# A change to a kernel

A Trainium2 kernel in raw Bass. Each change is traced through the code before it is run; then its result is given, and at the end why.

## The inputs

From the reference program:

~~~python
D_MODEL = 1024
BATCH = 1
SEQ = 512
DEPTH = 1
CHUNK = 64
HEAD_DIM = 64
RWKV_HEADS = 8
D_RWKV = RWKV_HEADS * HEAD_DIM
DECAY_LORA = 64
ICLR_LORA = 64
DECAY_SCALE = 0.606531
GN_EPS = 64e-5
ATT_HEADS = 8
D_ATT = ATT_HEADS * HEAD_DIM
IDX_HEADS = 8
IDX_DIM = 64
TOPK_MAX = 256
Q_BLOCK = 128
NORM_EPS = 1e-6
N_RWKV_COLS = 3 * D_RWKV + DECAY_LORA + ICLR_LORA + D_RWKV
N_DSA_COLS = 3 * D_ATT + D_ATT + IDX_HEADS * IDX_DIM + IDX_DIM + IDX_HEADS
N_MERGE_COLS = 2 * D_MODEL
N_IN = N_RWKV_COLS + N_DSA_COLS + N_MERGE_COLS
RWKV_SPLITS = (D_RWKV, 2 * D_RWKV, 3 * D_RWKV, 3 * D_RWKV + DECAY_LORA,
               3 * D_RWKV + DECAY_LORA + ICLR_LORA)
DSA_SPLITS = (D_ATT, 2 * D_ATT, 3 * D_ATT, 4 * D_ATT,
              4 * D_ATT + IDX_HEADS * IDX_DIM,
              4 * D_ATT + IDX_HEADS * IDX_DIM + IDX_DIM)
_first_inputs = first_inputs
_narrow_inputs = first_inputs
GRID_W = 64
CTX_LEN = 256
D_MIX = D_MODEL
CONV_CH = D_MIX // 2
CONV_WIDTH = 31
def setup_inputs(seed=0):
    out = dict(first_inputs(seed))
    for name, value in second_inputs(seed + 1).items():
        if name != "x":
            out[name + "_2"] = value
    for name, value in third_inputs(seed + 2).items():
        if name != "x":
            out[name + "_3"] = value
    return out
def setup_inputs(seed=0):
    import zlib
    import numpy as np
    out = dict(_drawn_inputs(seed))
    spreads = {}
    factors = {'q_gain': 5.89,
     'k_gain': 7.6,
     'b_mod_2': 2.92,
     'norm_mix_g_2': 8.0,
     'conv_b_2': 7.84,
     'conv_ln_g_2': 8.0,
     'conv_ln_b_2': 8.0,
     'rpb_2': 8.0,
     'norm_ffn_g_2': 6.184}
    for name, (base, spread) in spreads.items():
        noise = np.random.default_rng([zlib.crc32(name.encode()), seed]).standard_normal(out[name].shape)
        drawn = base * np.exp(spread * noise) if base else spread * noise
        out[name] = jnp.asarray(drawn.astype(out[name].dtype))
    for name, factor in factors.items():
        out[name] = (out[name] * factor).astype(out[name].dtype)
    return out
~~~

## The kernel

This version passes the check below. Parts that the changes do not touch are left out, as marked.

~~~python
from contextlib import ExitStack, nullcontext
import numpy as np
import concourse.bass as bass
from concourse import mybir
F32 = mybir.dt.float32
ALU = mybir.AluOpType
ACT = mybir.ActivationFunctionType
AXX = mybir.AxisListType.X
MUL, ADD, SUB, MAX, MIN = ALU.mult, ALU.add, ALU.subtract, ALU.max, ALU.min
P = 128
T = 512
D = 1024
KD = D // P
TB = T // P
L = 256
# ... lines 16 to 92 left out
        self.nc, self.ctx, self.A, self.plan = nc, ctx, arrays, plan
# ... lines 94 to 96 left out
        self.hT = sb("hT", [P, KD, T])
# ... lines 98 to 103 left out
        self.mstage = sb("modulation_rows", [P, 4, P])
# ... lines 105 to 213 left out
def blocks(w, c0, c1):
    kt = w.shape[0] // P
    width = min(SLOT // kt, 512)
    out = []
    for c in range(c0, c1, width):
        n = min(width, c1 - c)
        out.append(([(w[:, c:c + n].rearrange("(k p) c -> p k c", p=P), 0, n)], kt, n))
    return out
# ... lines 222 to 229 left out
def packed(A, i, parts=1):
# ... lines 231 to 246 left out
def activation_sum(ch, n, source=None):
# ... lines 248 to 252 left out
def activation_sums(ch, source=None):
# ... lines 254 to 256 left out
def seven_tiles(ch, tiles, b, natural, dst, before=None, plain_first=False):
# ... lines 258 to 266 left out
    def add(*steps, after_copy=False):
        def part(v, dve, ps, sig):
            if after_copy:
                v.after(by_act, copied)
            for out, x, op in steps:
                got = ps.rearrange("p (m t) -> p m t", m=2)
                v(dve.tensor_tensor(out, x, got, op), sig if out is steps[-1][0] else None)
        return part
# ... lines 275 to 281 left out
def seven_into_stream(ch, tiles, b, n, source, room, gains=None):
# ... lines 283 to 314 left out
def norm_beside_seven(norm, beside, summed=True):
# ... lines 316 to 322 left out
    beside.add(5, scalar=squares(6, norm.square(0), norm.square(1)), vector=None)
    beside.add(6, scalar=squares(7, norm.square(2), norm.square(3)), vector=norm.gather(1))
    beside.add(7, vector=seq(norm.gather(2), norm.gather(3)))
    beside.add(12, scalar=squares(13, norm.square(4), norm.square(5), norm.square_quarter(0)))
    beside.add(12, vector=seq(norm.gather(4), norm.gather(5)))
# ... lines 328 to 337 left out
def project(ch, nblocks, tiles, ahead=None, extra_sync=None, vector_first=None, vector_after=None, scalar_after=None,
            banks=BANKS, tensor_beside={}, vector_beside={}, scalar_beside={}, norm=None, normed_from=0, order=None, split=None,
            joined=None, early=None):
# ... lines 341 to 505 left out
    ch.used = first + nblocks
def weave(main, side):
    out = []
    for i in range(max(len(main), len(side))):
        out += [x[i] for x in (main, side) if i < len(x)]
    return out
# ... lines 512 to 538 left out
def turn_beside_choice(ch, band, i, m):
    dst, bias, first = band
    n = dst.shape[2]
    def part(a, act, ps, sig):
        for g in range(4):
            a(act.activation(dst[:, g, :], ps[:, 32 * g + first:32 * g + first + n], ACT.Identity, bias=bias[:, g:g + 1]),
              sig if g == 3 else None)
    return (None, "X", m, ch.mstage[:, i, :], T, (part, None))
def copy_to(out):
    return (lambda a, act, ps, sig: a(act.copy(out, ps), sig), None)
def act_to(out, func, **kw):
    return (lambda a, act, ps, sig: a(act.activation(out, ps, func, **kw), sig), None)
def inverse_root(a, act, out, src, scale, eps, done):
    a(act.activation(out, src, ACT.Ln, bias=eps, scale=scale))
    a(act.activation(out, out, ACT.Exp, scale=-0.5), done)
# ... lines 554 to 557 left out
class Norm:
    def __init__(self, ch, src, dst, ntok, gain, shift, bank, sq, room, tag="", order=None, banded=False):
        self.order, self.banded = order or list(range(src.shape[1])), banded
        self.ch, self.src, self.dst, self.n, self.gain, self.bias = ch, src, dst, ntok, gain, shift
# ... lines 562 to 578 left out
    def sum(self, pe):
# ... lines 580 to 603 left out
    def warm(self, a, act):
        a(act.activation(self.ch.sm[:, 188:189], self.ch.eps[:, 3:4], ACT.Ln, bias=self.ch.eps[:, 2:3]))
    def root(self, a, act):
        a.after(self.sums, 1)
        inverse_root(a, act, self.rstd, self.bank, 1.0 / (P * self.kt), self.ch.eps[:, 0:1], self.rooted)
    def add_shift(self, a, act):
# ... lines 610 to 615 left out
    def scale(self, v, dve):
# ... lines 617 to 625 left out
class ChainedNorm:
    def __init__(self, ch, gain, gain2, sq, order):
        self.ch, self.order, self.kt, self.sq = ch, order, KD, sq
# ... lines 629 to 632 left out
        self.rows = sq[0:2, 0, :]
# ... lines 634 to 641 left out
    def warm(self, a, act):
# ... lines 643 to 649 left out
    def sum(self, k):
# ... lines 651 to 670 left out
    def root(self, a, act):
# ... lines 672 to 675 left out
    def add_shift(self, a, act):
# ... lines 677 to 693 left out
    def spread(self, pe):
        pe.wait_ge(self.inverted.sem, self.inverted.at(1))
        for room, r in ((self.both_rooms, self.r2), (self.first_room, self.r1)):
            for i in range(4):
                ins = pe.matmul(room[:, i * P:(i + 1) * P], r[:, i:i + 1].to_broadcast([P, P]), self.ch.m("ident"),
                                start=True, stop=True)
            ins.then_inc(self.spread_out.sem, 1)
        self.spread_out.total += 2
    def scale(self, v, dve):
# ... lines 703 to 714 left out
def seq(*parts):
    def run(*engine):
        for part in parts:
            part(*engine)
    return run
# ... lines 720 to 722 left out
    def add(self, where, tensor=None, scalar=None, vector=None):
        place = int(np.floor(where))
        for parts, key, part in ((self.tensor, where, tensor), (self.scalar, place, scalar),
                                 (self.vector, place, vector)):
            if part:
                parts[key] = seq(parts[key], part) if key in parts else part
    def project(self, ch, nblocks, tiles, **options):
        project(ch, nblocks, tiles, tensor_beside=self.tensor, scalar_beside=self.scalar,
                vector_beside=self.vector, **options)
def beside_stream(norm, n0=0):
# ... lines 733 to 745 left out
def block1_start(ch, block):
    nc, A, ps = ch.nc, ch.A, ch.ps
    got_vec, got_masks, got_rest = ch.counters("vectors_loaded", "masks_loaded", "other_masks_loaded")
    got_x = ch.counters("x_loaded0", "x_loaded1")
    blank, zeroed, conditions, squares, gathered, sums, rooted, rows, staged, turned, ready = ch.counters(
        "rows_blank", "conditions_zeroed", "conditions_ready", "norm_squares", "norm_gathered", "norm_sums", "norm_root", "ada_rows",
        "rows_staged", "rows_turned", "h_ready")
    sq, rstd = ch.slot(4, 2), ch.slot(6)[:, 0, :]
    ada = (0, 1, 4, 5)
    for n, b in enumerate(ada):
        ch.free_at[b] = (rows.sem, rows.at(n + 1))
# ... lines 757 to 768 left out
    def modulation(pe, n):
# ... lines 770 to 772 left out
        for k in range(KD):
            if k == KD // 2:
                ch.block_wait(pe, ada[n])
# ... lines 776 to 780 left out
    def turn(pe, n):
        pe.wait_ge(staged.sem, staged.at(n + 1))
        pe.transpose(ps[:, 6 + n % 2, 0:P], ch.mstage[:, n, :], ch.m("ident")).then_inc(turned.sem, 1)
# ... lines 784 to 815 left out
    def _(act):
# ... lines 817 to 828 left out
        for n in range(4):
            a.after(rows, n + 1)
            a(act.copy(ch.mstage[:, n, :], ps[:, 4 + n % 2, 0:P]), staged)
    @block.vector
    def _(dve):
        v = Line(dve, ch.S["vector_step"])
        v(dve.memset(ch.mstage[:, :, :], 0.0), blank)
        v(dve.memset(ch.csil[:, :, :], 0.0))
        for i, e in enumerate((1e-6, 64e-5, 0.0, 1.0, 1e-30)):
# ... lines 838 to 844 left out
        for k in range(4):
            v(dve.tensor_tensor(ch.hT[:, k, :], ch.xT[:, k, :], rstd, MUL))
        for n, first in enumerate(ADA_ORDER):
            if n == 2:
                for k in range(4, KD):
                    v(dve.tensor_tensor(ch.hT[:, k, :], ch.xT[:, k, :], rstd, MUL))
# ... lines 851 to 856 left out
            else:
                for k in range(i, i + 4):
                    v(dve.tensor_scalar(ch.hT[:, k, :], ch.hT[:, k, :], ch.sm[:, 24 + k:25 + k], ch.mod1[:, k:k + 1],
# ... lines 860 to 865 left out
def block1_rwkv_projection(ch):
# ... lines 867 to 869 left out
    for dst, first, b in outs:
        group = []
        for j in range(1 if first == 12 else 4):
            t4 = tmp[:, (sum(map(len, groups)) + j) % 4, :]
            one_mu, mu = ch.sm[:, 32 + first + j:33 + first + j], ch.v("mu", first + j)
            def part_a(a, act, ps, sig, t4=t4, one_mu=one_mu):
                a(act.activation(t4, ps, ACT.Identity, scale=one_mu, bias=ch.eps[:, 2:3]), sig)
# ... lines 877 to 879 left out
            group.append((b, "T", j * P, ch.hT, T, (part_a, part_v)))
        groups.append(group)
    bands = bands2(ch, 0, 5)
    def rows(i, b):
        return (b, "M", 0, None, T, copy_to(ch.mstage[:, i % 4, :]))
    def turned(i, at):
        return turn_rows(ch, bands[i], i, at)
# ... lines 887 to 890 left out
    beside = Beside()
# ... lines 892 to 894 left out
        beside.project(ch, 16, woven, banks=4, ahead=1, extra_sync=load, joined=block, early=early)
def rwkv_prepare(ch, beside, k_at, r_at, g_at):
# ... lines 897 to 900 left out
    before, cum, inverse = ch.slot(8), ch.slot(5), ch.slot(10)
# ... lines 902 to 938 left out
    def sigmoids(first):
        def part(a, act):
            for j in (first, first + 1):
                for i, (out, bias) in enumerate(((before, "w0"), (key, "a0"))):
                    a.after(products, 2 * j + i + 1)
                    a(act.activation(out[:, j, :], ps[:, 4 + 2 * (j - first) + i, :], ACT.Sigmoid, bias=ch.v(bias, j)),
                      lora_out)
        return part
    def key_roots(a, act):
# ... lines 948 to 950 left out
        a(act.activation(kka, kka, ACT.Exp, scale=-0.5), roots)
    def exponents(a, act):
        a.after(cml_ready, 1)
        a(act.activation(inverse, cum, ACT.Exp, scale=-1.0), exps)
# ... lines 955 to 1001 left out
def rwkv_within_chunks(ch):
# ... lines 1003 to 1007 left out
    place = {h: q for q, h in enumerate(order)}
# ... lines 1009 to 1025 left out
    with nullcontext(ch.block) as block:
        @block.tensor
        def _(pe):
# ... lines 1029 to 1031 left out
            def turn_rows():
                i = next(rows_left, None)
                if i is None:
# ... lines 1035 to 1172 left out
def rwkv_chain(ch):
# ... lines 1174 to 1230 left out
    beside = Beside()
    beside.add(-1, seq(key_values(0), write_state(0), key_values(1)), None, update)
    places = [-0.5, -0.25, 0.25, 0.5, 1.0, 1.25, 1.75, 1.75, 2.25, 2.25, 2.75, 2.75, 3]
    for c in range(1, 8):
        beside.add(places[2 * c - 2], read_state(c))
        if c < 7:
            beside.add(places[2 * c - 1], write_state(c) if c == 6 else seq(write_state(c), key_values(c + 1)))
    tiles = [(0, "N", s * P, ch.hT, T, copy_to(v_keys[:, s, :])) for s in range(4)]
    beside.project(ch, 1, tiles, banks=2, ahead=4)
def rwkv_output(ch):
# ... lines 1241 to 1251 left out
    def pair_grams(j):
        def part(pe):
            for i, key in enumerate((bT, kdT)):
# ... lines 1255 to 1267 left out
    def pair_output(j):
        def part(pe):
# ... lines 1270 to 1278 left out
            for s in range(4):
                cols = slice(s * P, (s + 1) * P)
                for i, rows_of in enumerate((u, vN)):
# ... lines 1282 to 1330 left out
    def take_roots(a, act):
        for j in range(4):
            a.after(sums, 5 + j)
            a(act.activation(sq[j], ps[:, B0 + j, :], ACT.Ln, bias=ch.eps[:, 1:2], scale=1.0 / HD))
        for j in range(4):
            a(act.activation(sq[j], sq[j], ACT.Exp, scale=-0.5), roots)
        a(act.activation(gate, gate, ACT.Silu), roots)
    beside = Beside()
# ... lines 1339 to 1343 left out
    beside.add(4, seq(*[mean(j) for j in range(4)]), None, centre)
    beside.add(4.5, None, square)
    beside.add(4.5, seq(*[square_mean(j) for j in range(4)]), take_roots, finish)
    tiles = [(3 * b, "T", j * P, ch.hT, T, copy_to(dst[:, j, :])) for b, dst in ((0, q), (1, k)) for j in range(4)]
    beside.project(ch, 4, tiles, banks=2, ahead=1)
def head_norm(ch, beside, places, tiles, mask, width, bank, sq, rt, eps_col=0):
# ... lines 1350 to 1365 left out
    def root(i):
        def part(a, act):
# ... lines 1368 to 1370 left out
            a(act.activation(rt[:, i % 4, :], ps[:, bank + i % 2, :], ACT.Sqrt, bias=ch.eps[:, eps_col:eps_col + 1],
                             scale=1.0 / width), roots)
        return part
    def scale(i):
# ... lines 1375 to 1381 left out
    for i, n in enumerate(places[:len(tiles)]):
        beside.add(n, total(i), root(i), scale(i))
        if i + 1 < len(tiles):
            beside.add(n, None, square(i + 1))
class Attention:
    def __init__(self, ch, units, scale, bank, width, room, sinks=False):
        self.ch, self.units, self.scale, self.sinks = ch, units, scale, sinks
# ... lines 1389 to 1401 left out
        self.turns = self.N + 5
        self.group, g = [], 0
        for u in units:
            self.group.append(g)
            g += u["close"] is not None
# ... lines 1407 to 1411 left out
    def score(self, pe, i):
        if i < self.N:
            u = self.units[i]
            if i >= 2:
                pe.wait_ge(self.softened.sem, self.softened.at(i - 1))
                if self.units[i - 2]["plain"]:
                    pe.wait_ge(self.plain_scaled.sem, self.plain_scaled.at(i - 1))
            for k, c0 in u["keys"]:
                n = k.shape[-1] if len(k.shape) == 2 else k.shape[-1] * k.shape[-2]
                ins = pe.matmul(self.score_banks(i)[:, c0:c0 + n], u["q"], k, start=True, stop=True)
            ins.then_inc(self.scores.sem, 1)
            self.scores.total += 1
    def tensor(self, i):
        def part(pe):
            if i == 0:
                self.score(pe, 0)
            self.score(pe, i + 1)
# ... lines 1429 to 1438 left out
            if 3 <= i < self.N + 3:
# ... lines 1440 to 1444 left out
                for t, val in enumerate(vs):
# ... lines 1446 to 1450 left out
    def vector(self, i):
        def part(v, dve):
            if i < self.N:
# ... lines 1454 to 1460 left out
                for n, (b, c0, w) in enumerate(u["biases"]):
                    v(dve.scalar_tensor_tensor(s[:, c0:c0 + w], both[:, c0:c0 + w], self.sign * self.scale, b, MUL,
# ... lines 1463 to 1479 left out
            if i >= 5 and self.units[i - 5]["close"] is not None:
# ... lines 1481 to 1483 left out
    def scale_plain(self, a, act, i):
        if i < self.N and self.units[i]["plain"]:
# ... lines 1486 to 1488 left out
            for c0, w in self.units[i]["plain"]:
                a(act.mul(self.S[i % 3][:, c0:c0 + w], self.score_banks(i)[:, c0:c0 + w],
                          self.sign * self.scale), self.plain_scaled)
    def scalar(self, i):
        def part(a, act):
# ... lines 1494 to 1501 left out
            if i < self.N:
# ... lines 1503 to 1506 left out
                a(act.activation(s, s, ACT.Exp, bias=stat[:, 1:2], scale=self.sign, accum_out=stat[:, 2:3]), self.expd)
            self.scale_plain(a, act, i + 1)
        return part
    def spread(self, beside, places, first=0):
        for n, i in enumerate(range(first, self.turns)):
            beside.add(places[min(n, len(places) - 1)], self.tensor(i), self.scalar(i), self.vector(i))
class PairAttention:
    def __init__(self, ch, pairs, scale, bank, rooms, cols, lag=2, between={}, sets=1):
        self.ch, self.pairs, self.scale, self.bank, self.sets = ch, pairs, scale, bank, sets
# ... lines 1516 to 1525 left out
        self.turns = self.N + lag + 3
        self.group, g = [], 0
        for u in pairs:
            self.group.append(g)
            g += u["close"] is not None
# ... lines 1531 to 1534 left out
    def score(self, pe, i):
        if i < self.N:
            u = self.pairs[i]
            if i >= self.sets:
                pe.wait_ge(self.softened.sem, self.softened.at(2 * (i + 1 - self.sets)))
            for c0, k0, n in u["keys"]:
                for a in range(2):
                    ins = pe.matmul(self.scored(i, a)[:, c0:c0 + n], u["q"][a], u["k"][a][:, k0:k0 + n], start=True,
                                    stop=True)
            ins.then_inc(self.scores.sem, 1)
            self.scores.total += 1
# ... lines 1546 to 1567 left out
                                    stop=t == n - 1)
            if part == parts - 1:
                ins.then_inc(self.summed.sem, 1)
                self.summed.total += 1
    def tensor(self, i):
# ... lines 1573 to 1580 stand in the diff
            self.values(pe, j - 1, 0, parts)
            self.turn(pe, j, 1)
            if parts == 2:
                self.values(pe, j - 1, 1, parts)
        return part
    def vector(self, i):
        def part(v, dve):
            if i < self.N:
# ... lines 1589 to 1592 left out
                for a in range(2):
# ... lines 1594 to 1597 left out
                    v(dve.tensor_tensor_reduce(S, got, b, -self.scale, 3e38, ADD, MIN, self.st[:, 2 * (i % 3) + a, 1:2]),
# ... lines 1599 to 1609 left out
            if c >= 0 and self.pairs[c]["close"] is not None:
# ... lines 1611 to 1613 left out
    def scalar(self, i, between=None):
        def part(line, act):
            for a in range(2):
# ... lines 1617 to 1622 left out
                    line(act.copy(self.pT[2 * (j % 2) + a][:, 0:n], self.turned_to(a)[:, 0:n]), self.copied)
                if i < self.N:
                    x, stat = self.S[2 * (i % self.depth) + a][:, 0:self.pairs[i]["cols"]], self.st[:, 2 * (i % 3) + a, :]
                    line.after(self.softened, 2 * i + a + 1)
                    line(act.activation(x, x, ACT.Exp, bias=stat[:, 1:2], scale=-1.0, accum_out=stat[:, 2:3]), self.expd)
# ... lines 1628 to 1634 stand in the diff
            beside.add(max(np.ceil(where) - 1, -1) if i < len(places) else where, vector=self.vector(i))
def halves(n0, n1):
    return [n + h for n in range(n0, n1) for h in (-0.5, 0)]
def dsa_projection(ch):
    iq, ik = ch.slot(5), ch.slot(6)
# ... lines 1640 to 1654 left out
    tiles = [(0, "T", j * P, ch.hT, T, copy_to(iq[:, j, :])) for j in range(4)]
    keyed = (keys_and_weights, None)
    tiles += [(1, "T", 0, ch.hT, T, keyed)]
    tiles, n = modulated(ch, tiles, 2, bands2(ch, 5, 10))
    beside = Beside()
    weights_at = next(i for i, t in enumerate(tiles) if t[5] == keyed)
# ... lines 1661 to 1664 left out
    beside.project(ch, n, tiles, banks=6)
def dsa_scores(ch):
    ps = ch.ps
    iq, ik, score = ch.slot(5), ch.slot(6), ch.slot(8)
# ... lines 1669 to 1672 left out
    def tensor(pe):
        for i, (s, h) in enumerate(units):
# ... lines 1675 to 1680 left out
    def scalar(a, act):
        for i, (s, h) in enumerate(units):
# ... lines 1683 to 1686 left out
            a(act.activation(rel[:, i % 4, 0:n], ps[:, 4 + i % 4, 0:n], ACT.Relu, scale=HD ** -0.5), relus)
    def row(s):
        def part(v, dve):
            for h in range(8):
# ... lines 1691 to 1694 left out
                if h == 0:
                    v(dve.tensor_scalar(score[:, s, 0:n], rel[:, i % 4, 0:n], w, None, MUL), added)
                else:
                    v(dve.scalar_tensor_tensor(score[:, s, 0:n], rel[:, i % 4, 0:n], w, score[:, s, 0:n], MUL, ADD),
                      added)
        return part
    return tensor, scalar, seq(*[row(s) for s in range(1, 4)])
def dsa_select(ch):
    score, bias = ch.slot(8), ch.slot(7)
    best = ch.sm[:, 152:160]
    def run(v, dve):
        v(dve.tensor_copy(bias[:, 0, 0:P], ch.m("adm")))
        for s in range(1, 4):
            n = P * (s + 1)
            row = score[:, s, 0:n]
# ... lines 1710 to 1715 left out
def dsa_attention(ch, tiles):
    q, k, v, gate, bias, out = (ch.slot(9), ch.slot(10), ch.slot(4), ch.slot(3), ch.slot(7), ch.slot(11))
    pairs, both = [], (slice(0, 64), slice(64, 128))
    for j in range(4):
        for s in range(4):
            n = P * (s + 1)
            def close(line, dve, ps, sig, j=j):
                line(dve.tensor_tensor(out[:, j, :], ps, gate[:, j, :], MUL), sig)
            pairs.append(dict(
                q=[q[rows, j, s * P:(s + 1) * P] for rows in both], k=[k[rows, j, 0:n] for rows in both], keys=[(0, 0, n)],
                bias=[bias[:, s, 0:n]] * 2, biased=n, cols=n,
                v=[[v[:, t, (2 * j + a) * HD:(2 * j + a + 1) * HD] for t in range(s + 1)] for a in range(2)],
# ... lines 1728 to 1734 stand in the diff
    block1_rwkv_projection(ch)
    rwkv_within_chunks(ch)
    rwkv_chain(ch)
    rwkv_output(ch)
    dsa_projection(ch)
# ... lines 1740 to 1750 stand in the diff
    tiles = []
    for b in range(2):
        for j in range(4):
            def part(v, dve, ps, sig, n=4 * b + j):
                v(dve.tensor_tensor(merged[:, n, :], ps, ga[:, n, :], MUL), sig)
            tiles.append((b, "T", j * P, y, T, (None, part)))
# ... lines 1757 to 1759 left out
    tiles, beside, opened = [], Beside(), ch.counter("f_sigmoids")
    ch.counter("h_sums")
    beside.add(-1, vector=seq(weight_sum(ch, own - 4, 0), weight_sum(ch, own - 4, 1), activation_sum(ch, 0), activation_sum(ch, 1),
                              weight_sum(ch, own - 4, 2), activation_sum(ch, 2), weight_sum(ch, own - 4, 3), activation_sum(ch, 3)))
    for b in range(2):
        dst = quarters(gb[:, 4 * b:4 * b + 4, :])
        seven_tiles(ch, tiles, b, False, dst, plain_first=b == 0)
        for n, quarter in ([(1, 0), (4, 3), (5, 1), (6, 2)] if b == 0 else quarters_done(b)):
            beside.add(7 * b + n, scalar=silu_quarter(ch, dst[quarter], 6 * b + n, ACT.Sigmoid, opened))
    tiles = [t[0:3] + (ch.hT,) + t[4:] for t in tiles]
# ... lines 1770 to 1778 left out
            tiles.append((2 + b, "T", j * P, yb, T, (None, part)))
    beside.project(ch, 4, tiles)
    tiles = []
# ... lines 1782 to 1784 left out
    norm = Norm(ch, ch.xT, ch.hT, T, [ch.sm[:, 24 + i:25 + i] for i in range(8)],
                [ch.mod2[:, i, 0:1] for i in range(8)], 7, ch.slot(0), ch.slot(10), order=STREAM_DONE, banded=True)
    context = Norm(ch, ctxT, hcT, L, [ch.sm[:, 32 + i:33 + i] for i in range(8)],
                   [ch.mod2[:, i, 1:2] for i in range(8)], 6, ch.slot(3), ch.slot(4), "context_")
    aux = ch.counter("aux_loaded")
    beside = Beside()
# ... lines 1791 to 1795 left out
    def context_squares(a, act):
        a.after(aux, 16)
        seq(*[context.square(k) for k in range(8)])(a, act)
    context_gathers = seq(*[context.gather(k) for k in range(1, 7)])
    beside.add(-1, vector=seq(activation_sums(ch, merged), block2_gains(ch)))
    for n in range(4):
# ... lines 1802 to 1808 stand in the diff
    w, m = A["w_in"], blocks(A["w_mod_2"], 0, 6144)
    ada = [packed(A, i, 2) for i in (0, 1, 4, 5)] + [blocks(A["w_ada"], c, c + 512)[0] for c in (2048, 2560)]
    lora, k, r = [packed(A, i) for i in (2, 3, 6)]
    v, g = [blocks(w, c0, c1)[0] for c0, c1 in ((1024, 1536), (1664, 2176))]
# ... lines 1813 to 1819 stand in the diff
    def part(v, dve):
        for o, j, c, g in ((24, 8, 0, "norm_mix_g_2"), (32, 8, 1, "norm_mix_g_2"), (40, 32, 0, "norm_ffn_g_2")):
            v(dve.scalar_tensor_tensor(ch.sm[:, o:o + 8], ch.mod2[:, j:j + 8, c], 1.0, ch.v(g, 0, 8), ADD, MUL))
    return part
def conv_taps(ch, vpad, y, j):
    def run(v, dve):
# ... lines 1826 to 1834 left out
def conv_norm(ch, y, sq, room, bank):
    ps = ch.ps
    mean, rstd = room[:, 0, :], room[:, 1, :]
    sums, centred, squares, root, made = ch.counters("cn_sums", "cn_centred", "cn_squares", "cn_root", "cn_made")
# ... lines 1839 to 1856 left out
    def scale(v, dve):
        v.after(root, 1)
# ... lines 1859 to 1864 left out
    def take_root(a, act):
        a.after(sums, 2)
        inverse_root(a, act, rstd, ps[:, bank, :], 1.0 / 512, ch.eps[:, 0:1], root)
    def finish(a, act):
        for j in range(4):
            a.after(centred, 5 + j)
            a(act.activation(y[:, j, :], sq[:, j, :], ACT.Silu, bias=ch.v("conv_ln_b_2", j),
                             scale=ch.v("conv_ln_g_2", j)), made)
    return (total, square_total), (square, take_root, finish), (centre, scale)
# ... lines 1874 to 1889 left out
def neighbourhood_attention(ch, block, finish_convolution):
# ... lines 1891 to 1894 left out
    def load(sp):
        softened = att.softened
# ... lines 1897 to 1903 left out
    for j in range(4):
        def close(line, dve, ps, sig, j=j):
            line(dve.tensor_copy(by_token(out[:, j, :]), by_band(ps)), sig)
        for s, (group, near) in enumerate(((0, v[0:2]), (1, shifted[0:2]), (3, shifted[1:3]), (4, v[2:4]))):
# ... lines 1908 to 1917 left out
    ch.free_at[block] = (multiplied.sem, multiplied.at(2))
# ... lines 1919 to 1930 left out
            a(act.copy(v[4 + s], ch.ps[:, 7 - s, :]), there)
        return part
    def context_there(pe):
        pe.wait_ge(there.sem, there.at(2))
    between = {i: context_products(i // 2, i % 2) for i in range(4)}
    between[4] = context_there
    att = PairAttention(ch, pairs, HD ** -0.5, 0, [ch.hT[:, :, :].rearrange("p k t -> p (k t)"), ch.spare[:, :]], T,
                        lag=3, between=between, sets=2)
    beside = Beside()
    for i in range(att.turns):
        beside.add(-1, att.tensor(i), att.scalar(i, finish_convolution if i == 0 else None), att.vector(i))
        if 1 <= i < 3:
            beside.add(-1, scalar=context_copy(i - 1))
    beside.project(ch, 0, [], extra_sync=load)
def value_tiles(ch):
    v = ch.slot(3, 2)
    return ([v[:, t, :] for t in range(6)],
            [v[:, 6, :], v[:, 7, :], ch.slot(1, 2).rearrange("p a t -> p (a t)")[:, 3072:3584]])
def block2_mixer(ch, norm):
# ... lines 1950 to 1963 left out
    tiles = [(0, "T", j * P, hcT, L, copy_to(k[:, j, T:T + L])) for j in range(4)]
# ... lines 1965 to 1967 left out
    for j in range(4):
        tiles.append((1, "T", j * P, ch.hT, T, copy_to(a_[:, j, :])))
        def part_a(a, act, ps, sig, j=j):
            a(act.activation(sig_g[:, j, :], ps, ACT.Sigmoid), sig)
        def part_v(v_, dve, ps, sig, j=j):
            v_(dve.tensor_tensor(by_token(vpad[:, j, 15:15 + T]), by_band(a_[:, j, :]), by_band(sig_g[:, j, :]), MUL), sig)
        tiles.append((2, "T", j * P, ch.hT, T, (part_a, part_v)))
    tiles += [(0, "T", j * P, ch.hT, T, copy_to(k[:, j, 0:T])) for j in range(4)]
    tiles += [(3, "T", j * P, ch.hT, T, copy_to(q[:, j, :])) for j in range(4)]
# ... lines 1977 to 1984 left out
    tiles += [(4, "N", s * P, ch.hT, T, (take_values(s), None)) for s in range(4)]
    (total, square_total), (square, take_root, finish), (centre, scale) = conv_norm(ch, y, ch.slot(5), ch.slot(6), 7)
    vector_beside = {5 + 2 * j: conv_taps(ch, vpad, y, j) for j in range(4)}
    project(ch, 5, tiles, banks=7, vector_first=clear_ends,
            vector_after=seq(clear_context_bias(ch, norm), scale_table(ch, 0), scale_table(ch, 1), centre, scale), norm=norm,
# ... lines 1990 to 1992 left out
    both, tiles, out = ch.slot(7, 2), [], ch.used
    for b in range(2):
        seven_into_stream(ch, tiles, b, 4 * b, both, ch.slot(3)[:, b, :], [ch.mod2[:, 16 + n, 0:1] for n in range(8)])
    norm = Norm(ch, ch.xT, None, T, None, None, 7, ch.slot(4), ch.slot(5), order=STREAM_DONE)
# ... lines 1997 to 2015 left out
    beside = Beside()
    norm_beside_seven(norm, beside, summed=False)
    first_sums = [activation_sum(ch, n, both) for n in (0, 1)] + [weight_sum(ch, out, n) for n in (0, 1)]
    last_sums = [x for n in (2, 3) for x in (activation_sum(ch, n, both), weight_sum(ch, out, n))]
    beside.add(-1, scalar=warm_root, vector=seq(*first_sums, *last_sums))
# ... lines 2021 to 2024 left out
    beside.add(5, vector=seq(weigh, gain_pairs))
    with nullcontext(ch.block) as block:
        beside.project(ch, 2, tiles, banks=6, ahead=RING + 1, extra_sync=load)
        ch.keep_parts(ch.ring[:, 3, :], [ch.spare[:, 0:2048], ch.spare[:, 2048:4096]])
        rows = route(ch, norm, block, len(tiles))
        return experts(ch, block, *rows)
def router_views(ch):
    row = ch.mstage[:, :, :].rearrange("p a c -> p (a c)")
# ... lines 2033 to 2035 left out
def affinity_views(ch):
    row = ch.mstage[:, :, :].rearrange("p a c -> p (a c)")
# ... lines 2038 to 2040 left out
def route(ch, norm, block, ntiles):
# ... lines 2042 to 2047 left out
    logit, root = ch.slot(4)[:, 3, :], norm.rstd[0:2, :]
# ... lines 2049 to 2054 left out
    (quarter_logits, quarters_taken, logits, roots, roots_turned, inverted, turned, copied, softmax_steps, expd, aff_turned,
     spread, taken, chosen, chosen_turned, marked, counted) = ch.counters(
# ... lines 2057 to 2066 left out
    def _(pe):
# ... lines 2068 to 2093 left out
        for s in range(4):
            ins = pe.transpose(ps[:, 0, 2 * s:2 * s + 2], root[:, s * P:(s + 1) * P], ch.m("ident")[0:2, 0:2])
# ... lines 2096 to 2106 left out
        ins.then_inc(spread.sem, 1)
# ... lines 2108 to 2121 left out
        for sig, n in ((quarter_logits, 1), (turned, 8), (logits, 1), (roots_turned, 1), (aff_turned, 1), (spread, 1),
# ... lines 2123 to 2125 left out
    def _(act):
        a = Line(act, ch.S["scalar_step"])
        def copy_rows(n):
            a.after(turned, n + 1)
            a(act.activation(hN[:, n // 2, (n % 2) * 512:(n % 2 + 1) * 512], ps[:, 2 + n % 3, :], ACT.Identity,
                             scale=rstd[:, n // 2:n // 2 + 1], bias=ch.eps[:, 2:3]), copied)
        a.after(norm.sums, 1)
        a(act.activation(root, norm.bank[0:2, :], ACT.Sqrt, bias=ch.eps[0:2, 0:1], scale=1.0 / D), roots)
# ... lines 2134 to 2140 left out
        a.after(spread, 1)
# ... lines 2142 to 2171 left out
def experts(ch, block, rows_there, gains_there):
# ... lines 2173 to 2175 left out
    oh = ch.mstage[:, 2:4, :].rearrange("p a c -> p (a c)").rearrange("p (s c) -> p s c", c=CAP)
# ... lines 2177 to 2181 left out
    rows = ch.slot(4)[:, 1, :]
# ... lines 2183 to 2187 left out
    norm = ChainedNorm(ch, ch.v("norm_final_g_2", 0, 8), ch.v("norm_g_even_3", 0, 8), ch.slot(0), LAST_ORDER)
# ... lines 2189 to 2205 left out
    def halves(e):
        return ((0, slice(0, 256)), (7, slice(256, 512))) if e == 0 else ((0, slice(0, 512)),)
# ... lines 2208 to 2211 left out
    def _(pe):
        def gather(e):
# ... lines 2214 to 2219 left out
            for bank, c in halves(e):
# ... lines 2221 to 2226 left out
        def turn_gathered(e):
            for i, (bank, c) in enumerate(halves(e)):
# ... lines 2229 to 2345 left out
        norm.sum(0)(pe)
# ... lines 2347 to 2349 left out
    def _(act):
        a = Line(act, ch.S["scalar_step"])
        def take_gathered(e):
            for i, (bank, c) in enumerate(halves(e)):
# ... lines 2354 to 2373 left out
        norm.warm(a, act)
# ... lines 2375 to 2379 left out
    def _(dve):
# ... lines 2381 to 2391 left out
        def modulated_rows(e):
            for i, (bank, c) in enumerate(halves(e)):
# ... lines 2394 to 2405 left out
        def add(e, some=range(8)):
            for i in some:
                n = (LAST_ORDER if e == E_ - 1 else scatter_order)[i]
                v.after(scattered, 8 * e + i + 1)
                v(dve.scalar_tensor_tensor(ch.xT[:, n, :], ps[:, scatter_banks(e, i // 2)[i % 2], :],
                                           ch.mod2[:, 40 + n, 0:1], ch.xT[:, n, :], MUL, ADD), added)
# ... lines 2412 to 2440 left out
    ch.used = first + 12 * E_
# ... lines 2442 to 2444 left out
def block2_mixer_plan(A):
    w = blocks(A["w_in_2"], 0, 2560)
    return [w[3], w[0], w[1], w[2], w[4]] + blocks(A["w_out_2"], 0, D)
def block2_plan(A):
    out = block2_mixer_plan(A)
    for e in range(E_):
# ... lines 2451 to 2454 left out
        for i in range(4):
# ... lines 2456 to 2458 left out
            else:
                rows = [A["w_down_2"][e, j * 512:(j + 1) * 512, i // 2 * 512:(i // 2 + 1) * 512] for j in (i % 2 * 2, i % 2 * 2 + 1)]
                out.append(([(w.rearrange("(p t) c -> p t c", t=4), 4 * j, 512) for j, w in enumerate(rows)], 8, 512))
    return out
def even_gating(ch, beside, n0):
# ... lines 2464 to 2471 left out
    loaded, var_ready, root, normed, mixed, gated = ch.counters(
# ... lines 2473 to 2483 left out
    def layer_norm(s):
        def part(line, dve):
            if s == 0:
                line.after(root, 1)
# ... lines 2488 to 2493 left out
    def deviation(a, act):
        a.after(var_ready, 1)
        a(act.activation(mv[:, :, 1], mv[:, :, 1], ACT.Sqrt, bias=ch.eps[:, 0:1]), root)
# ... lines 2497 to 2523 left out
    beside.add(1, scalar=deviation)
# ... lines 2525 to 2527 left out
def window_attention(ch):
    q, kv, gate = ch.slot(9, 2), ch.slot(11), ch.slot(2, 2)
    k, v = kv[:, 0:2, :], kv[:, 2:4, :].rearrange("p a t -> p (a t)").rearrange("p (s c) -> p s c", c=256)
    band = ch.slot(7).rearrange("p a t -> p (a t)")
    dist, mask = band[:, 0:384], band[:, 384:768]
    bias = [band[:, 768 + i * 384:768 + (i + 1) * 384] for i in range(2)]
    loaded = ch.counter("bias_loaded")
    def load(sp):
        sp.dma_start(band[:, 0:768], ch.A["band"]).then_inc(loaded.sem, 16)
# ... lines 2537 to 2556 left out
    tiles = [(b, "T", j * P, ch.hT, T, act_to(gate[:, 4 * b + j, :], ACT.Silu)) for b in range(2) for j in range(4)]
# ... lines 2558 to 2561 left out
    beside = Beside()
    att = Attention(ch, units, P ** -0.5, bank=3, width=1, room=ch.slot(4, 2), sinks=True)
    att.spread(beside, halves(0, 2) + [2, 2.5, 3] + sorted(halves(4, 8) + [4, 6] + [*range(8, 22)] + [8.5, 11.5, 14.5, 17.5, 19.5]))
    for n in range(4):
        beside.add(n, vector=activation_sum(ch, n, a_out))
# ... lines 2567 to 2569 left out
    beside.project(ch, 4, tiles, banks=3, extra_sync=load)
def share_tiles(ch, source, per, nblocks):
    tiles = []
# ... lines 2573 to 2576 left out
            tiles.append((b, "T", j * P, source, T, (None, part)))
    return tiles
def add_to_stream(ch, source, per, nblocks, norm, vector={}, scalar_first=nothing, **options):
    tensor, scalar, gathers = beside_stream(norm)
    tensor[-1] = options.pop("tensor_first", nothing)
    scalar[-1] = seq(scalar_first, norm.warm)
    project(ch, nblocks, share_tiles(ch, source, per, nblocks), banks=7, tensor_beside=tensor, scalar_beside=scalar,
            vector_beside=both(vector, gathers), **options)
# ... lines 2585 to 2587 left out
def silu_quarter(ch, x, done, function=ACT.Silu, sig=None):
# ... lines 2589 to 2593 left out
def even_start(ch, norm, raw, raws, block):
# ... lines 2595 to 2598 left out
    tiles = []
    first = ch.used
    beside = Beside()
# ... lines 2602 to 2616 left out
        tiles.append((0, "T", j * P, raw, T, (None, part)))
# ... lines 2618 to 2620 left out
    beside.add(-1 + 4 / KD, seq(norm.sum(1), norm.sum(2)))
    beside.add(-1 + 5 / KD, norm.sum(3))
    beside.add(-1 + 6 / KD, seq(norm.sum(4), norm.sum(5)))
    beside.add(-1 + 7 / KD, seq(norm.sum(6), norm.sum(7)))
    beside.add(2 / KD, norm.turn)
    beside.add(7 / KD, norm.spread)
# ... lines 2627 to 2632 left out
    for i, (dst, natural) in enumerate(dsts):
        b, n0 = i + 1, 4 + 7 * i
        seven_tiles(ch, tiles, b, natural, quarters(dst, natural), plain_first=b == 1)
# ... lines 2636 to 2642 left out
    beside.project(ch, 6, tiles, banks=6, norm=norm, normed_from=4, order=[2, 4, 3, 5, 0, 1], joined=block)
    return norm
def even_layer(ch):
    u = ch.slot(0, 2)
    tiles = []
    q, kv = ch.slot(9, 2), ch.slot(11)
    vb = kv[:, 2:4, :].rearrange("p a t -> p (a t)").rearrange("p (s c) -> p s c", c=256)
    tiles = []
    for b in range(2):
        seven_tiles(ch, tiles, b, False, quarters(q[:, 4 * b:4 * b + 4, :]))
    tiles += [(2, "T", j * P, ch.hT, T, copy_to(kv[:, j, :])) for j in range(2)]
    tiles += [(2, ("N", 256, 512), s * P, ch.hT, T, copy_to(vb[:, s, :])) for s in range(4)]
    beside = Beside()
# ... lines 2656 to 2658 left out
    beside.project(ch, 3, tiles, banks=4, extra_sync=load)
    window_attention(ch)
    bounds, gates = odd_bounds(ch)
    heads, first, tiles = ch.slot(2, 2), ch.used, []
# ... lines 2663 to 2665 left out
    norm = Norm(ch, ch.xT, ch.hT, T, [ch.v("norm_g_odd_3", i) for i in range(8)], None, 7, ch.slot(9), ch.slot(0),
                order=STREAM_DONE)
    beside = Beside()
    norm_beside_seven(norm, beside)
    beside.add(-1, scalar=seq(gates, norm.warm), vector=seq(activation_sums(ch, heads), bounds))
# ... lines 2671 to 2673 left out
    beside.project(ch, 2, tiles, banks=7)
    return norm
def odd_bounds(ch):
    differences = ch.counter("bounds_differences")
    def subtract(v, dve):
        for i, n in enumerate(("hgrn_gamma_fwd_3", "hgrn_gamma_bwd_3")):
            v(dve.tensor_tensor(ch.sm[:, 16 * i:16 * i + 16], ch.v(n, 16, 16), ch.v(n, 0, 16), SUB), differences)
    def gate(a, act):
        a.after(differences, 2)
        a(act.activation(ch.sm[:, 32:64], ch.sm[:, 0:32], ACT.Sigmoid, scale=-1.0))
        a(act.activation(ch.sm[:, 0:32], ch.sm[:, 0:32], ACT.Sigmoid))
# ... lines 2685 to 2692 left out
def head_scaled(ch, v, dve, h, done):
    root = head_roots(ch)[1][:, 4 * h:4 * h + 4].unsqueeze(2).to_broadcast([P, 4, P])
    out, got = (x.rearrange("p (s v) -> p s v", v=P) for x in (ch.slot(8)[:, h, :], ch.ps[:, 3 + h % 2, :]))
    v(dve.tensor_tensor(out, got, root, MUL), done)
def odd_tail(ch, G):
# ... lines 2698 to 2705 left out
    def root(a, act):
        inverse_root(a, act, roots, sums, 1.0 / P, ch.eps[:, 0:1], rooted)
    def scale(h):
# ... lines 2709 to 2733 left out
def odd_group(ch, G, norm, block):
# ... lines 2735 to 2758 left out
    tiles = []
    seven_tiles(ch, tiles, 0, False, quarters(F), plain_first=not G)
# ... lines 2761 to 2767 left out
    def gates(d, quarter, done):
# ... lines 2769 to 2889 left out
    def root(h):
# ... lines 2891 to 2946 left out
    beside = Beside()
# ... lines 2948 to 2971 left out
        beside.add(where, scalar=part)
    for i in range(7):
        beside.add(chain[i], vector=step(i))
# ... lines 2975 to 2982 left out
        beside.add(where, vector=part)
# ... lines 2984 to 2994 left out
def odd_layer(ch, norm):
    for G in range(4):
        odd_group(ch, G, norm if G == 0 else None, ch.block if G else None)
    roots, scale, turn, gate, heads = odd_tail(ch, 3)
# ... lines 2999 to 3003 left out
    norm = even_layer(ch)
# ... lines 3005 to 3019 left out
        ch = Chip(nc, ctx, A, plan(A))
# ... lines 3021 to 3029 left out
    rows = out.rearrange("(k p) t -> p k t", p=P)
# ... lines 3031 to 3075 left out
    rows = [np.broadcast_to(np.asarray(inputs[n]).reshape(1, -1), (P, np.asarray(inputs[n]).size))
            for n in ("gmlp_ln_g_3", "gmlp_ln_b_3", "gmlp_b_s_3")]
# ... lines 3078 to 3082 left out
def kernel(**inputs):
# ... lines 3084 to 3087 left out
    A = {n: nc.dram_tensor("in_" + n, a.shape, F32, kind="ExternalInput").ap() for n, a in arrays.items()}
# ... lines 3089 to 3092 left out
~~~

## The check

Each version is built for the chip and then run in the instruction-level simulator with its race detector on. The run must end, and the outputs must be finite and agree with the reference within bounds. A version can fail by a data race, a semaphore race, a deadlock, NaN or inf, wrong values, a read of memory that it has not written, or a refusal by the build. The simulator fills memory that was never written with NaN and refuses most reads of bytes that still belong to an earlier tile.

## Change 1, to the kernel above

~~~diff
--- before.py
+++ after.py
@@ -1573,8 +1573,6 @@
         j = i - self.lag
         parts = 2 if self.lag > 2 and i + 1 >= self.N else 1
         def part(pe):
-            if i == 0:
-                self.score(pe, 0)
             self.between.get(i, nothing)(pe)
             self.score(pe, i + 1)
             self.turn(pe, j, 0)
@@ -1628,7 +1626,10 @@
             if between:
                 between(line, act)
         return part
-    def spread(self, beside, places):
+    def first_score(self, pe):
+        self.score(pe, 0)
+    def spread(self, beside, places, opening=None):
+        beside.add(places[0] if opening is None else opening, self.first_score)
         for i in range(self.turns):
             where = places[min(i, len(places) - 1)]
             beside.add(where, self.tensor(i), self.scalar(i))
@@ -1728,7 +1729,7 @@
                 col=s * P, close=close if s == 3 else None))
     beside = Beside()
     att = PairAttention(ch, pairs, HD ** -0.5, 3, [ch.slot(0, 2).rearrange("p k t -> p (k t)"), ch.spare[:, :]], T)
-    att.spread(beside, [-1] * 2 + halves(0, 8))
+    att.spread(beside, [-0.25, 0.25, 0.5, 0.75, 1, 1.25] + halves(2, 8), opening=-1)
     beside.project(ch, 2, tiles, banks=3)
 def block1(ch):
     A = ch.A
@@ -1740,11 +1741,12 @@
     score_tensor, score_scalar, score_vector = dsa_scores(ch)
     gate, ga = ch.slot(3), ch.slot(5, 2)
     gates = [(0, "T", j * P, ch.hT, T, act_to(gate[:, j, :], ACT.Silu)) for j in range(4)]
-    tiles = [(2 * i + 1, "T", j * P, ch.hT, T, act_to(ga[:, 4 * i + j, :], ACT.Sigmoid)) for i in range(2) for j in range(4)]
+    tiles = [(b, "T", j * P, ch.hT, T, act_to(ga[:, 4 * i + j, :], ACT.Sigmoid)) for i, b in enumerate((1, 4)) for j in range(4)]
     bands = gate_bands(ch) + bands2(ch, 10, 12)
-    rows = [(b, "M", 0, None, T, copy_to(ch.mstage[:, i, :])) for i, b in enumerate((2, 4, 5, 6))]
-    tiles = gates + tiles[0:4] + rows[0:1] + tiles[4:8] + rows[1:4]
-    tiles += [turn_beside_choice(ch, band, i, m) for i, (band, m) in enumerate(zip(bands, (8, 13, 14, 15)))]
+    rows = [(b, "M", 0, None, T, copy_to(ch.mstage[:, i, :])) for i, b in enumerate((2, 3, 5, 6))]
+    turns = [turn_beside_choice(ch, band, i, m) for i, (band, m) in enumerate(zip(bands, (8, 9, 13, 15)))]
+    tiles = (gates + tiles[0:4] + rows[0:2] + turns[0:1] + tiles[4:5] + turns[1:2] + rows[2:3] + tiles[5:6] + rows[3:4]
+             + turns[2:3] + tiles[6:7] + turns[3:4] + tiles[7:8])
     project(ch, 7, tiles, banks=4, tensor_beside={-1: score_tensor}, scalar_beside={-1: score_scalar},
             vector_beside={-1: score_vector}, vector_after=dsa_select(ch))
     merged, gb, y, yb, tmp = ga, ch.slot(0, 2), ch.slot(2), ch.slot(11), ch.slot(9)
@@ -1802,7 +1804,8 @@
         beside.add(1 + n, vector=weight_sum(ch, own + 1, n))
     beside.add(2, scalar=context_squares)
     beside.add(3, vector=context_gathers)
-    beside.add(4, context.sum, seq(context.root, context.add_shift, norm.warm), context.scale)
+    beside.add(5, context.sum)
+    beside.add(4, None, seq(context.root, context.add_shift, norm.warm), context.scale)
     beside.project(ch, 2, tiles, banks=6, extra_sync=load)
     return norm
 def block1_plan(A):
@@ -1813,7 +1816,7 @@
     return ([ada[0], ada[1], lora, k, ada[2], ada[3], r, m[0], m[1], v, m[2], g, m[3], m[4], None, None]
             + blocks(w, 3200, 3712) + blocks(w, 2176, 2688) + [None, None] + blocks(w, 2688, 3200)
             + weave(blocks(w, 4224, 4736) + joined(w, [(4736, 4808)]), m[5:10]) + blocks(w, 3712, 4224)
-            + weave(blocks(w, 4808, 5832), ada[4:6]) + m[10:12] + blocks(A["w_a_out"], 0, 1024)
+            + blocks(w, 4808, 5320) + ada[4:6] + blocks(w, 5320, 5832) + m[10:12] + blocks(A["w_a_out"], 0, 1024)
             + blocks(w, 5832, 6856) + blocks(A["w_b_out"], 0, 1024)
             + blocks(A["w_o"], 0, 1024))
 def block2_gains(ch):
~~~

### Trace

1. The diff in order:
   - `PairAttention.tensor`: the `i == 0` call of `self.score(pe, 0)` goes. This concerns the score PSUM banks and the `scores` counter.
   - `PairAttention.spread`: gains `first_score` and `opening`, and adds `score(pe, 0)` once as a tensor part.
   - `dsa_attention`: new places, `opening=-1`.
   - `block1` gate projection: second `ga` group moves from block 3 to 4, rows from blocks 2, 4, 5, 6 to 2, 3, 5, 6, turns interleaved, `m` indices 8, 9, 13, 15.
   - Context norm: tensor part moves from 4 to 5; scalar and vector stay at 4.
   - `block1_plan`: weight blocks reordered.

2. Gate plan. The old weave gave g0, ada4, g1, ada5, then m10, m11. The new list gives g0, ada4, ada5, g1, m10, m11. With the 3712 block as block 0, g0 is 1, ada4 is 2, ada5 is 3, g1 is 4, and m10 and m11 are 5 and 6. `enumerate((1, 4))` and rows `(2, 3, 5, 6)` match, and each row keeps the weight it had before.

3. Turn indices. Tiles 0-3 are gates, 4-7 are `ga`, 8 and 9 are rows 0 and 1, 10 is turn 0, 11 is `ga` 4, 12 is turn 1, 13 is row 2, 14 is `ga` 5, 15 is row 3, 16 is turn 2, 17 is `ga` 6, 18 is turn 3, 19 is `ga` 7. Rows sit at 8, 9, 13, 15, exactly `(8, 9, 13, 15)`. Each row writes its own `ch.mstage[:, i, :]`, and its turn follows. Blocks 5 and 6 now finish before block 4. How `project` releases ring slots is in left-out lines, so that stays undecided.

4. Does the context norm lock? Scalar and vector parts of place 4 need `context.sum`, now at tensor key 5. For the Tensor queue to reach key 5 it must not need work that Scalar or Vector does after place 4. `banks=6`, so tile 5 uses a bank not used by tile 4 and does not wait for tile 4 or later to be evacuated. The gathers are at vector place 3, ahead of `context.scale`. On these lines no cycle appears.

5. DSA attention through `spread`, with N = 16, lag 2 and sets 1. `first_score` is at -1. Part 0 is at -0.25: its `score(1)` waits `softened.at(2 * (1 + 1 - 1))`, that is 2, from `vector(0)` at max(ceil(-0.25) - 1, -1) = -1. Part 1 is at 0.25: `score(2)` waits 4, from `vector(1)` at place 0. Part 3 at 0.75 issues `score(4)`, which waits 8, from `vector(3)` at ceil(0.75) - 1 = 0. `vector(4)`, part at 1, is also at place 0 and needs `score(4)` from 0.75, before key 1. The last parts, from the 19th on, stay at 7. All 16 scores are issued: one by `first_score`, 15 by `score(pe, i + 1)`. This use closes.

6. Is `spread` the only user of `tensor`? No. `neighbourhood_attention` builds a `PairAttention` with `lag=3, between=between, sets=2` and then runs, in consecutive printed lines, `for i in range(att.turns): beside.add(-1, att.tensor(i), att.scalar(i, ...), att.vector(i))`. It never calls `spread` or `first_score`. The diff has no hunk there.

7. Could `between[0]` issue the missing score? `between = {i: context_products(i // 2, i % 2) for i in range(4)}` is unchanged code that passed while `tensor(0)` itself issued `score(0)`. It concerns context products, and nothing in the diff gives it a new call. So the first call here is `score(pe, 1)` from part 0.

8. Count of `scores` in that use. The pairs come from 4 values of `j` and 4 groups `s`; their construction is partly left out, with 16 as the natural count, and the argument needs only N. `tensor(i)` calls `score(i + 1)`, guarded by `if i < self.N`, so units 1 to N - 1 are issued: N - 1 increments, each `ins.then_inc(self.scores.sem, 1)`. Before the change there were N.

9. First trips, with sets 2. `score(1)` needs no softened wait and raises `scores` to 1. The Vector wait for unit i's scores is in left-out lines 1589 to 1592; the one increment per unit implies a target of i + 1. Under that target `vector(0)` starts after unit 1's matmuls and reads `scored(0, a)`, which no unit 0 matmul filled, so it works on old bank contents. It still gives its two softened steps: the scalar line waits `line.after(self.softened, 2 * i + a + 1)`.

10. Middle trips. `score(2)` waits `softened.at(2 * (2 + 1 - 2))`, that is 2, met by `vector(0)`. It raises `scores` to 2, which releases `vector(1)`. `score(3)` waits 4, met by `vector(1)`, and raises `scores` to 3 for `vector(2)`. Every unit runs one score late, each reading its own set, so nothing stops here.

11. Last trip, N = 16. `score(15)` is the final increment and brings the count to 15. `vector(14)` is released by it. `vector(15)` needs 16, and part 15's `score(16)` fails the guard. No later score exists. Scalar then waits for `softened` 31 in `scalar(15)`, a value only `vector(15)` can give, and the Tensor queue's turn of unit 15 depends on that exponential. Vector, Scalar and Tensor all stop.

12. Could an earlier finding come first? The stale read in step 9 concerns PSUM banks used by the preceding projection. The Trainium skill's page on PSUM states that concurrent accesses by two engines to one bank and quadrant collide. Whether the previous evacuations are ordered before `vector(0)` depends on left-out joins. The values would also be wrong, but the run does not reach a comparison of outputs.

13. Weighing: the reordered gate projection and the DSA places check out as far as printed. The certain fault is the second user of `PairAttention`, which loses `score(0)` and is one increment short. Its effect on every schedule is a Vector wait that is never met; a race or NaN from the stale bank is only possible. The forecast is a hang in the neighbourhood attention.

Verdict before the run: it deadlocks (chance of passing: 3 in 100).

### Result

The version deadlocked.

~~~text
DeadlockException: Deadlock detected!
simulate(): machine quiescent with 13 timeline(s) still parked — deadlock:
  Core 0: ACT waits for DVE, DVE waits for PE, PE waits for ACT.
  Core 0: ACT is stuck at I-7770 (Activation, kernel.py:1625): scores_scaled (Sem172) is 62 and must be >= 63. DVE I-21117 (ISA, kernel.py:1596) would add 1, but comes 2 instructions after I-8057, where DVE is stuck; 33 more instructions would add to it.
  Core 0: DVE is stuck at I-8057 (EventSemaphore, just before kernel.py:1596): scores (Sem171) is 31 and must be >= 32. PE I-14132 (Matmult, kernel.py:1421) would add 1, but comes 3071 instructions after I-7492, where PE is stuck; 32 more instructions would 
~~~

## Trying a fix

Steps 6 and 11 found this. Sixteen earlier scores plus fifteen make `scores` 31, not 32; DVE stops. `scores_scaled` stays 62, short of ACT's 63, which is `scalar(15)`. The loop in `neighbourhood_attention` must issue `first_score` itself; its `sets=2` order then returns.

~~~diff
--- before.py
+++ after.py
@@ -1941,4 +1941,5 @@
                         lag=3, between=between, sets=2)
     beside = Beside()
+    beside.add(-1, att.first_score)
     for i in range(att.turns):
         beside.add(-1, att.tensor(i), att.scalar(i, finish_convolution if i == 0 else None), att.vector(i))
~~~

`Beside.add` chains parts of one key in order, so `score(0)` again precedes `between[0]` and `score(1)`, exactly as before the change. `scores` reaches 32 and releases the last unit. The run already passed the block 1 changes without a stop, a race or NaN being reported. What remains is wrong values there, for example from the reordered blocks or turns, which only the final comparison would show. Chance of passing: 90 in 100.

The patched version passed the check.

The run confirms the cause and cures the fault: unit 0's score is issued again, first at key -1, and the patched version, not run on a chip, passes. Nothing of the change is given up, and no order is added beyond that before the change. The other printed `PairAttention` use goes through `spread`, so no second place needs mending. The reordered blocks and new places passed only together; no hunk was tested alone.

## Why change 1 failed

The deciding rule comes from the code: one increment per `score` call, against a wait counted per unit. Before the change `tensor(0)` issued `score(0)` itself, so every user of `tensor` was covered, whether it went through `spread` or not.

A chip would hang too, since the code itself can never satisfy the wait (not run).

The trace in hindsight. The forecast was right. Steps 6, 8 and 11 decided it: the second user without `spread`, N - 1 increments, and the last unit with no later score.

Step 9 inferred the Vector target i + 1, whose line is left out, from the one increment per unit, and step 8 took N = 16 as natural; the message's counts support both. Step 11's Tensor wait was also unseen; the message says only that PE waits for ACT. Steps 3 and 4 left the ring release and evacuations partly open; the patched version keeps those hunks and passes, which settles them for this check. Step 12's stale unit 0 is absent from the patched version.

To carry over. When a first-iteration call moves out of a shared method into one caller, find every other place that calls the method directly and recount its semaphore increments against the last wait.
